# A change to a kernel

A Trainium2 kernel in Tile. Each change is traced through the code before it is run; then its result is given, and at the end why.

## The inputs

From the reference program:

~~~python
D_MODEL = 1024
BATCH = 1
SEQ = 1024
DEPTH = 2
DEC_BATCH = 8
DEC_SEQ = 8
PAST_LEN = 512
PAGE_SIZE = 128
N_META = 16
N_A_LAYERS = DEPTH // 2
N_B_LAYERS = DEPTH - N_A_LAYERS
H_A = 8
DK_A = D_MODEL // (2 * H_A)
DV_A = D_MODEL // H_A
CHUNK_A = 64
GATE_CAP = 15.0
H_B = 16
DH_B = D_MODEL // H_B
Q_BLOCK = 128
D_FF = -(-8 * D_MODEL // (3 * 256)) * 256
EPS = 1e-6
kernel_name = 'fox_mlstm_yoco_step'
_drawn_inputs = setup_inputs
def setup_inputs(seed: int = 0) -> dict:
    key = jax.random.key(seed)
    ks = jax.random.split(key, 32)
    f32 = jnp.float32
    n_pages = PAST_LEN // PAGE_SIZE
    n_phys = (DEC_BATCH * n_pages * 5) // 4
    HK, HV, HD = H_A * DK_A, H_A * DV_A, H_B * DH_B
    def nrm(k, shape, scale=1.0):
        return jax.random.normal(k, shape, f32) * scale
    def gain(k, shape):
        return 1.0 + 0.05 * jax.random.normal(k, shape, f32)
    page_table = jax.random.permutation(ks[8], n_phys)[:DEC_BATCH * n_pages].reshape(DEC_BATCH, n_pages).astype(jnp.int32)
    return {
        'x_prompt': nrm(ks[0], (BATCH, SEQ, D_MODEL)),
        'x_sample': nrm(ks[1], (DEC_BATCH, DEC_SEQ, D_MODEL)),
        'state_C': nrm(ks[2], (N_A_LAYERS, DEC_BATCH, H_A, DK_A, DV_A), 0.5),
        'state_n': nrm(ks[3], (N_A_LAYERS, DEC_BATCH, H_A, DK_A), 0.5),
        'state_m': nrm(ks[4], (N_A_LAYERS, DEC_BATCH, H_A)),
        'cache_k': nrm(ks[5], (n_phys, PAGE_SIZE, H_B, DH_B)),
        'cache_v': nrm(ks[6], (n_phys, PAGE_SIZE, H_B, DH_B)),
        'cache_logf': jax.nn.log_sigmoid(3.0 + nrm(ks[7], (n_phys, PAGE_SIZE, H_B))),
        'page_table': page_table,
        'meta_tokens': nrm(ks[9], (N_META, D_MODEL)),
        'norm_a': gain(ks[10], (N_A_LAYERS, D_MODEL)),
        'w_in_a': nrm(ks[11], (N_A_LAYERS, D_MODEL, 2 * HK + 2 * HV + 2 * H_A), D_MODEL ** -0.5),
        'b_ig_a': nrm(ks[12], (N_A_LAYERS, H_A), 0.5),
        'b_fg_a': 3.0 + nrm(ks[13], (N_A_LAYERS, H_A), 0.5),
        'mh_norm_a': gain(ks[14], (N_A_LAYERS, H_A, DV_A)),
        'w_out_a': nrm(ks[15], (N_A_LAYERS, HV, D_MODEL), HV ** -0.5),
        'norm_kv': gain(ks[16], (D_MODEL,)),
        'w_kvf': nrm(ks[17], (D_MODEL, 2 * HD + H_B), D_MODEL ** -0.5),
        'b_fg_b': 3.0 + nrm(ks[18], (H_B,), 0.5),
        'k_norm_b': gain(ks[19], (DH_B,)),
        'norm_b': gain(ks[20], (N_B_LAYERS, D_MODEL)),
        'w_qo_b': nrm(ks[21], (N_B_LAYERS, D_MODEL, HD + D_MODEL), D_MODEL ** -0.5),
        'q_norm_b': gain(ks[22], (N_B_LAYERS, DH_B)),
        'w_out_b': nrm(ks[23], (N_B_LAYERS, HD, D_MODEL), HD ** -0.5),
        'norm_ffn': gain(ks[24], (DEPTH, D_MODEL)),
        'w_gate_up': nrm(ks[25], (DEPTH, D_MODEL, 2 * D_FF), D_MODEL ** -0.5),
        'w_down': nrm(ks[26], (DEPTH, D_FF, D_MODEL), D_FF ** -0.5),
        'norm_final': gain(ks[27], (D_MODEL,)),
    }
def setup_inputs(seed=0):
    import zlib
    import numpy as np
    out = dict(_drawn_inputs(seed))
    spreads = {}
    factors = {'cache_logf': 2.945, 'norm_b': 8.0, 'q_norm_b': 8.0}
    for name, (base, spread) in spreads.items():
        noise = np.random.default_rng([zlib.crc32(name.encode()), seed]).standard_normal(out[name].shape)
        drawn = base * np.exp(spread * noise) if base else spread * noise
        out[name] = __import__('jax').numpy.asarray(drawn.astype(out[name].dtype))
    for name, factor in factors.items():
        out[name] = (out[name] * factor).astype(out[name].dtype)
    return out
~~~

## The kernel

This version passes the check below. Parts that the changes do not touch are left out, as marked.

~~~python
from contextlib import ExitStack
from itertools import chain
import concourse.bass as bass
import concourse.tile as tile
from concourse import mybir
from concourse.masks import make_identity
F32 = mybir.dt.float32
F32R = mybir.dt.float32r
I32 = mybir.dt.int32
AF = mybir.ActivationFunctionType
ALU = mybir.AluOpType
AX = mybir.AxisListType
PSUM = bass.MemoryType.PSUM
DRAM = bass.MemoryType.DRAM
P = 128
# ... lines 16 to 19 left out
NM = 16
SEQ = 1024
T0 = NS + NM
T = T0 + SEQ
NP = NM + SEQ
TT = [(0, T0)] + [(T0 + P * i, T0 + P * (i + 1)) for i in range(SEQ // P)]
NT = len(TT)
# ... lines 27 to 31 left out
HA, DK, DV = 8, 64, 128
# ... lines 33 to 50 left out
LAYERS = (Columns(NM, 0), Columns(0, NM))
# ... lines 52 to 58 left out
        self.both = [(cut(slots[2 + i]), cut(slots[6 + i])) for i in range(4)]
# ... lines 60 to 69 left out
    def sums(self, x, engine=None):
# ... lines 71 to 82 left out
class TwoNorms:
    def __init__(self, net, H, a, g, pp, Tx):
        self.net, self.y1, self.y2, self.g, self.pp, self.T = net, H[a], H[a + 1], g, pp, Tx
        self.x, self.s, self.r = net.X[a + 1], a + 1, net.nr
        self.lo, self.hi = slice(0, 4), slice(4, 8)
# ... lines 88 to 105 left out
    def second_a(self):
        lo, hi, y2 = self.lo, self.hi, self.y2
        self.net.nc.scalar.copy(self.T[1][0], self.y1[:, self.lo])
        self.sub(y2[:, lo], y2[:, hi], y2[:, lo])
    def second_b(self):
        net = self.net
        net.nc.scalar.copy(self.x[0][:, self.lo], self.y2[:, self.lo])
# ... lines 113 to 115 left out
    def second_c(self):
        for z, t in enumerate(self.t2):
            self.net.nc.scalar.copy(self.T[2][0][:, 2 * z : 2 * z + 2], t)
        self.low(self.x[1][:, self.lo], self.y2[:, self.lo], self.x[0][:, self.lo])
    def second_d(self):
        for z, t in enumerate(self.t2):
            self.low(self.T[2][1][:, 2 * z : 2 * z + 2], t, self.T[2][0][:, 2 * z : 2 * z + 2])
        self.net.nc.scalar.copy(self.x[0][:, self.hi], self.y2[:, self.hi])
    def third_a(self):
        for z, t in enumerate(self.t2):
            ks = slice(4 + 2 * z, 6 + 2 * z)
# ... lines 127 to 129 left out
    def third_c(self):
        self.net.nc.scalar.copy(self.T[4][0], self.y1[:, self.hi])
# ... lines 132 to 141 left out
class Net:
    def __init__(self, ctx, tc, I, O):
        self.ctx, self.tc, self.nc, self.I, self.O = ctx, tc, tc.nc, I, O
# ... lines 145 to 152 left out
    def mm3(self, ps, sh, sl, mh, ml, first, last):
        mm = self.nc.tensor.matmul
        mm(ps, sh, mh, start=first, stop=False)
        mm(ps, sh, ml, start=False, stop=False)
        mm(ps, sl, mh, start=False, stop=last)
    def consts(self):
        nc, I = self.nc, self.I
# ... lines 160 to 162 left out
        self.ident = c.tile([P, P], F32, name="ident")
        make_identity(nc, self.ident)
# ... lines 165 to 173 left out
        with self.pool("g0") as gp, self.pool("g0p", space=PSUM) as pp:
# ... lines 175 to 178 left out
            nc.tensor.transpose(ps, rows, self.ident[:8, :8])
            nc.vector.tensor_copy(self.gain[:, G_A : G_A + 8], ps)
    def gains(self, rows):
        nc, I = self.nc, self.I
        for at, src, n in (
            (G_F, I["norm_ffn"].rearrange("l d -> (l d)"), 16), (G_KV, I["norm_kv"], 8), (G_B, I["norm_b"][0], 8),
            (G_FIN, I["norm_final"], 8), (G_MH, I["mh_norm_a"][0].rearrange("h d -> (h d)"), 8),
        ):
# ... lines 187 to 190 left out
    def load_w(self, pieces, g=None, nk=KT, keep=None, later=None, to=None):
# ... lines 192 to 212 left out
        if g is None:
            nc.scalar.copy(hi, raw)
# ... lines 215 to 223 left out
    def split(self, src, hi, lo):
        self.nc.scalar.copy(hi, src)
# ... lines 226 to 258 left out
        at = [(w, k) for w, a, b in zip(parts, ks, ks[1:]) for k in range(b - a)]
# ... lines 260 to 268 left out
    def place(self, nm):
        self.turn[nm] += 1
        SL = self.cols.SL
        a = ("ns", "nq", "nf").index(nm) * 2 * SL + self.turn[nm] % 2 * (SL if nm != "nf" else 4)
        return self.sq[:, a : a + (SL if nm != "nf" else 4)]
    def add_sq(self, H, t, m, sp, x, late=KT - 1):
# ... lines 275 to 294 left out
    def root(self, t, pp, **kw):
# ... lines 296 to 303 left out
        f = self.place("nf")[:NR]
        nc.scalar.activation(f[:, :NC], ps[:NR, :NC], AF.Sqrt, scale=1.0 / D, bias=self.eps[:NR])
        return [ps, f]
    def diag(self, st):
# ... lines 308 to 311 left out
        nc.vector.tensor_tensor(out=d, in0=self.ident[:NR, :NR].unsqueeze(1).broadcast_to([NR, NC, NR]),
                                in1=f[:, :NC].unsqueeze(2).broadcast_to([NR, NC, NR]), op=ALU.mult)
        st.append(d)
    def spread(self, st, r):
# ... lines 316 to 318 left out
        nc.scalar.copy(r, ps[:, :SL])
# ... lines 320 to 324 left out
    def norm_jobs(self, H, t, g, r, pp=None):
# ... lines 326 to 328 left out
        def scaled(z):
            ks = slice(2 * z, 2 * z + 2)
# ... lines 331 to 338 left out
            nc.scalar.copy(xh[:, ks], y)
        def low(z):
            ks = slice(2 * z, 2 * z + 2)
            nc.vector.tensor_tensor(out=xl[:, ks], in0=ys.pop(z), in1=xh[:, ks].bitcast(F32), op=ALU.subtract)
        def product(k):
            if k < KT:
                y = ys[k] = pp.tile([P, 512], F32, name=self.uid("npy"), tag="n")[:, :SL]
                nc.vector.tensor_tensor(out=y, in0=H[t][:, k], in1=r, op=ALU.mult)
                nc.scalar.copy(xh[:, k], y)
# ... lines 348 to 361 left out
    def run(self):
        nc, tc, I, O, ctx = self.nc, self.tc, self.I, self.O, self.ctx
# ... lines 364 to 368 left out
        with ExitStack() as c1:
# ... lines 370 to 373 left out
            with ExitStack() as c2:
                vp = c2.enter_context(self.pool("vH"))
                vt = vp.tile([P, NT * HA * (DV + 1)], F32, name="vA")
                heads = self.phase_a(vt)
                SL = self.cols.SL
                H = [vt[:, KT * a : KT * b].rearrange("p (k n) -> p k n", k=KT) for a, b in self.cols.TS]
                raws = [tuple(vt[:, b : b + KT * P].rearrange("p (k n) -> p k n", k=KT) for b in (a, a + KT * P))
                        for a in (0, KT * SL)]
                self.nr = vt[:, KT * T : KT * T + SL]
                self.w2 = vt[:, :1024].rearrange("p (k n) -> p k n", k=2)
# ... lines 384 to 409 left out
    def mlp(self, H, raws, w, l, heads=None, cb=None):
# ... lines 411 to 414 left out
        self.sums = {}
        with self.pool(self.uid("nsp")) as sp, self.pool(self.uid("npp"), bufs=2, space=PSUM) as pn:
            self.ny = lambda nm: sp.tile([P, 2, SL], F32, name=nm, tag="ny", bufs=3)
# ... lines 418 to 420 left out
            self.sq = sp.tile([P, 4 * SL + 8], F32, name=f"sq{l}")
            self.turn = {"ns": 0, "nq": 0, "nf": 0}
# ... lines 423 to 428 left out
            with ExitStack() as c:
                fixed.enter_context(self.tc.manual_schedule(engines={E.PE}))
                wp = c.enter_context(self.pool(self.uid("wo")))
                pp = c.enter_context(self.pool(self.uid("po"), bufs=4, space=PSUM))
# ... lines 433 to 458 left out
                def unit(t, m, x):
                    ps = pp.tile([P, 512], F32, name=self.uid("pops"), tag="po")
# ... lines 461 to 468 left out
                    self.add_sq(H, t, m, sp, x, KT - 1 if t < 2 else KT - 3)
# ... lines 470 to 540 left out
            with cw if not cb else ExitStack(), turned:
                each = lambda t, m, x: self.add_sq(H, t, m, sp, x, KT - 4)
# ... lines 543 to 554 left out
def values_a(self, v, kp, gates, w_in, c3):
    nc, I = self.nc, self.I
# ... lines 557 to 562 left out
    with ExitStack() as cw, self.pool("ppA0", bufs=4, space=PSUM) as pp:
# ... lines 564 to 566 left out
        rr, ss = (xr.tile([P, NT], F32, name=nm, bufs=1) for nm in ("rr", "ss"))
# ... lines 568 to 618 left out
        def high(i):
            nc.scalar.copy(xh[:, :, TT[i][0] : TT[i][1]], hr[i][0][:, :, : size(i)])
        def low(i):
            at = slice(*TT[i])
# ... lines 623 to 635 left out
        def turn(i):
            n = size(i)
            for g in range(2):
                ps = xps[i, g] = tp.tile([P, 4, P], F32, name=self.uid("xps"), tag="xps")
                for k in range(4):
                    f = 4 * g + k
                    nc.tensor.transpose(ps[:, k, :n], xin[i][:n, f * P : (f + 1) * P], self.ident[:n, :n])
        def halves(i):
            n, (t0, t1) = size(i), TT[i]
            for g in range(2):
                ks = slice(4 * g, 4 * g + 4)
# ... lines 647 to 653 left out
        def squares(i):
            n = size(i)
            x = xin.pop(i)[:n]
            nc.scalar.activation(x, x, AF.Square, accum_out=ss[:n, i : i + 1])
            nc.scalar.activation(rr[:n, i : i + 1], ss[:n, i : i + 1], AF.Sqrt, scale=1.0 / D, bias=self.eps[:n])
# ... lines 659 to 674 left out
        for i in range(NT + LAG):
# ... lines 676 to 705 left out
            if i == 7:
                ps = tp.tile([P, 4, P], F32, name="gpsF", tag="xps").rearrange("p a b -> p (a b)")
                nc.tensor.transpose(ps[:, : NG - G_F], rows, self.ident[: NG - G_F, : NG - G_F])
# ... lines 709 to 738 left out
        after = None
# ... lines 740 to 771 left out
def phase_a(self, vt):
    nc, I, O = self.nc, self.I, self.O
# ... lines 774 to 777 left out
    v = lambda i: vt[:, i * HA * (DV + 1) : (i + 1) * HA * (DV + 1)].rearrange("p (h d) -> p h d", h=HA)
# ... lines 779 to 876 left out
    nc, I = self.nc, self.I
# ... lines 878 to 889 left out
def cache_prep(self, lp, cs, lt, on, pp, tag):
    nc = self.nc
    ps = pp.tile([P, 512], F32, name="csps", tag=tag)
    for n in range(NPG):
        nc.tensor.transpose(ps[:, n * P : n * P + P], lp[:, n].rearrange("p b h -> p (b h)"), self.ident)
    nc.scalar.activation(lt, ps, AF.Copy, scale=-1.0)
    nc.gpsimd.memset(on, 1.0)
    nc.vector.tensor_tensor_scan(cs, on, lt, 0.0, ALU.mult, ALU.add)
    nc.vector.tensor_copy(self.clast, cs[:, PAST - 1 : PAST])
    for q in range(NQ):
        nc.gpsimd.dma_start(self.csE.rearrange("b (h q) k -> q b h k", q=NQ)[q].rearrange("b h k -> (b h) k"), cs)
@_add(Net)
def rec_prep(self, kp, gates, rp, pp):
    nc, I, O = self.nc, self.I, self.O
    tm, den, ssq = self.fin
    if True:
# ... lines 906 to 935 left out
        nc.gpsimd.affine_select(out=cap0[:, NS:], in_=cap0[:, NS:], compare_op=ALU.is_ge, fill=NEG, base=-NS,
                                pattern=[[0, NM]], channel_multiplier=1)
# ... lines 938 to 947 left out
        if True:
# ... lines 949 to 955 left out
            for dst, src in ((li, gates[:, :, :8]), (lf, lf_)):
                yield
                for q in range(3):
# ... lines 959 to 962 left out
                    for i in range(i0, i0 + 3):
                        t0, t1 = TT[i]
                        nc.tensor.transpose(ps[:, t0 - base : t1 - base], src[: t1 - t0, i, :],
                                            self.ident[: t1 - t0, : t1 - t0])
                    nc.scalar.copy(dst[:, base:end], ps[:, : end - base])
# ... lines 968 to 973 left out
            for s in range(NB):
                c = slice(s * NQ, (s + 1) * NQ)
# ... lines 976 to 1002 left out
            for g in ((0,), (1, 2, 3, 4), (5, 6, 7, 8)):
                L = TT[g[0]][1] - TT[g[0]][0]
                ps = pp.tile([P, 4, 104], F32, name=self.uid("tps"), tag="r")
                for x, i in enumerate(g):
                    nc.tensor.transpose(ps[:L, x], stk[:, TT[i][0] : TT[i][1]], self.ident[:104, :104])
# ... lines 1008 to 1016 left out
def recurrence(self, kp, rec, v, qkD, fill, gate):
    nc, I, O = self.nc, self.I, self.O
# ... lines 1019 to 1025 left out
    C = self.C
    E = mybir.EngineType
    with ExitStack() as cr, self.pool("recAp", bufs=2, space=PSUM) as pp:
# ... lines 1029 to 1034 left out
        with self.pool("sampA") as sp:
            R = self.chunk_load(0, r0, *args)
            N = dict(eb=r0.tile([P, HA, P], F32, name="eb1", tag="eb", bufs=2))
            self.first_load(R, sp)
# ... lines 1039 to 1043 left out
            self.first_queries(R, sp)
# ... lines 1045 to 1050 left out
            self.chunk_out(0, R, r0, *args, den, ssq, f, sp)
            ahead = r0.tile([P, HA, P], F32, name="eb2", tag="eb", bufs=2)
            nc.gpsimd.dma_start(ahead, eD[:, TT[2][0] : TT[2][1]].partition_broadcast(P))
            self.first_states(R, sp, pp, v, wcS, bm, f, self.decay_steps(1, N, tm, cap), N)
# ... lines 1055 to 1110 left out
def last_state(self, C, pp, rp):
    nc, O = self.nc, self.O
    for a in range(2):
        cs = C[a * 64 : a * 64 + 64]
        nc.gpsimd.dma_start(O["p_C"][0, 0, a::2].rearrange("j k v -> k j v"), cs[:, :, :DV])
# ... lines 1116 to 1119 left out
    nc.tensor.transpose(ps[:4, :], n, self.ident)
# ... lines 1121 to 1145 left out
def first_load(self, R, sp):
    nc, I = self.nc, self.I
    W = 4 * 96 + 16
    qq = sp.tile([P, 512 + 2 * W], F32, name="qq")
    R["q2"] = qq[:, :512].rearrange("p (j z t) -> p j z t", z=2, t=NS)
    R["qms"] = [qq[:, 512 + z * W : 512 + z * W + W] for z in range(2)]
    R["y"] = [sp.tile([P, 2, DV], F32, name=f"y{g}") for g in range(4)]
    R["km"] = [sp.tile([T0, HA, 2, DK], F32, name="km0"),
               qq[:T0, : HA * P].rearrange("p (h a k) -> p h a k", h=HA, a=2)]
    R["jk"] = sp.tile([P, DV], F32, name="jk0")
    C0 = R["C0"] = sp.tile([P, 4, HA, DV + 1], F32, name="C0")
    n0 = R["n0"] = sp.tile([32, 2, DK], F32, name="n0")
# ... lines 1158 to 1163 left out
def first_sums(self, R, pp):
    nc = self.nc
    ps = pp.tile([P, 512], F32, name="n0p", tag="sps")
    nc.tensor.transpose(ps[:, :32], R["n0"].rearrange("p a k -> p (a k)"), self.ident[:32, :32])
# ... lines 1168 to 1183 left out
def chunk_scores(self, i, R, rp, pp, kp, C, v, qkD, eD, wD, tm, f):
# ... lines 1185 to 1188 left out
    for j in range(4):
        for g in range(2):
            r = slice(g * 64, g * 64 + 64)
# ... lines 1192 to 1199 left out
def chunk_keys(self, i, R, pp, tm):
# ... lines 1201 to 1204 left out
    for j in range(4):
        nc.tensor.transpose(kps[:L, j, :], qk[:, 4 + j, :L], self.ident)
# ... lines 1207 to 1211 left out
def first_queries(self, R, sp):
# ... lines 1213 to 1222 left out
def chunk_state(self, i, R, pp, kp, C, v, qkD, eD, wD, tm, wcP, f):
    nc = self.nc
    Cn, Cw = C[i % 2], C[2]
    s = slice(NS, T0) if i == 0 else slice(0, P)
    for z in range(2):
        js = slice(2 * z, 2 * z + 2)
# ... lines 1229 to 1233 left out
        if i == 0:
            nc.scalar.copy(Cn[:, js, :], ps)
# ... lines 1236 to 1241 left out
def chunk_out(self, i, R, rp, pp, kp, C, v, qkD, eD, wD, tm, den, ssq, f, sp=None, exp=None, then=None, between=None, after=None):
# ... lines 1243 to 1245 left out
    at, qw = R["eb"], R["qw"]
    W = 96
    nps = []
    def done(ps, g, hs):
        hx = slice(hs[0], hs[0] + 3, 2)
        nc.vector.tensor_copy(den[:L, i, hx], ps[:L, :, DV])
        if i == 0:
            y = R["y"][g]
            nc.scalar.copy(y[:L], ps[:L, :, :DV])
# ... lines 1255 to 1257 left out
        else:
            nc.scalar.copy(v(i)[:L, hx, :DV], ps[:L, :, :DV])
    new = lambda g: pp.tile([P, 2, DV + 1], F32, name=f"nps{i}{g}", tag="nps")
    def carried(ps, first):
        for x in range(2):
            for a in range(2):
                r, j = slice(a * 64, a * 64 + 64), x if first else 2 + x
                nc.tensor.matmul(ps[a][:L, x, :], qw[r, j, :], Cp[r, j, :], start=(first and x == 0),
                                 stop=(not first and x == 1), skip_group_check=True)
    if i == 0:
        for g, hs in enumerate(((0, 2), (4, 6), (1, 3), (5, 7))):
            f(4)
            ps = new(g)
            for x, h in enumerate(hs):
# ... lines 1272 to 1274 left out
                for a in range(2):
                    rr = slice(a * 64, a * 64 + 64)
# ... lines 1277 to 1322 left out
def first_states(self, R, sp, pp, v, wcS, bm, f, steps, N):
    nc, O = self.nc, self.O
    C0 = R["C0"]
    for j in range(4):
# ... lines 1327 to 1334 left out
        for h in range(HA):
            ps = pp.tile([P, DV + 1], F32, name=f"cs{j}{h}", tag="cps")
# ... lines 1337 to 1350 left out
    nn = sp.tile([P, 32], F32, name="nnS")
    nc.vector.tensor_copy(nn, C0[:, :, :, DV].rearrange("p j h -> p (j h)"))
    ps = pp.tile([P, P], F32, name="nnp", tag="cps")
    nc.tensor.transpose(ps[:32, :], nn, self.ident)
# ... lines 1355 to 1360 left out
def norm_heads(self, t, v, rp):
    nc = self.nc
    tm, den, ssq = self.fin
    g = slice(3 * t, 3 * t + 3)
# ... lines 1365 to 1382 left out
def gate_head(self, t, h, v, og, pp, tag):
# ... lines 1384 to 1388 left out
    for i in GRP[t]:
        t0, t1 = TT[i]
        nc.tensor.transpose(ps[:, t0 - g0 : t1 - g0], v(i)[: t1 - t0, h, :DV], self.ident[: t1 - t0, : t1 - t0])
# ... lines 1392 to 1395 left out
def ffn(self, H, l, weights, order, TA, pn, pair, each, early, end=None):
    nc, I = self.nc, self.I
# ... lines 1398 to 1406 left out
    with self.pool(f"ffn{l}") as fp, self.pool(f"ffnp{l}", space=PSUM) as pp:
# ... lines 1408 to 1416 left out
        bank = lambda nm: pp.tile([P, 512], F32, name=self.uid(nm), tag="d", bufs=6)
# ... lines 1418 to 1421 left out
        class Unit:
# ... lines 1423 to 1452 left out
            def m1_out(u, h):
                u.c[h] = place()
                nc.scalar.copy(u.c[h], u.ps[h, 1])
# ... lines 1456 to 1496 left out
        sums = [(j, c) for j in range(NC) for c in range(0, 512, P)]
# ... lines 1498 to 1522 left out
        runs = (((0, 1), range(7)),) if each else (((0, 1), range(5)), ((0,), (5, 6)), ((1,), (5, 6)))
# ... lines 1524 to 1614 left out
        with fixed(E.DVE, E.Activation):
# ... lines 1616 to 1676 left out
            tail = None if each else Tail(self, fp, bank, pn, fs0[:, 1024:])
# ... lines 1678 to 1686 left out
            def square(t, m):
# ... lines 1688 to 1690 left out
                elif t > 1:
                    tail.square(t, m)
# ... lines 1693 to 1695 left out
            for i, (hs, z, c) in enumerate(seq if each else seq[:-2]):
# ... lines 1697 to 1712 left out
                for m, h in [(m, h) for h in hs for m in range(4)] if apart else [(m, h) for m in range(4) for h in hs]:
                    ms = slice(m * P, m * P + P)
# ... lines 1715 to 1747 left out
                if not each and i == len(seq) - 4:
                    tail.gains()
                if not each and i == len(seq) - 3:
                    tail.second()
# ... lines 1752 to 1768 left out
            else:
                tail.finish(acc, [(wpart[i], hpart[i, 1]) for i in range(len(seq) - 2, len(seq))])
class Tail:
    def __init__(self, net, fp, bank, pn, place):
        self.net, self.bank, self.pn = net, bank, pn
        self.TT, self.TS = net.cols.TT, net.cols.TS
        self.at = self.TT[DONE[3][0]][0]
# ... lines 1776 to 1802 left out
    def turn(self, ps, i, k):
        self.net.nc.tensor.transpose(ps[:, k % 4 * P : k % 4 * P + P], self.net.H[:, k, slice(*self.TT[i])], self.net.ident)
# ... lines 1805 to 1845 left out
        sums = (self.sum, self.last)
# ... lines 1847 to 1850 left out
def final(self, t, fp, pools):
# ... lines 1852 to 1857 left out
    def turn(t0, t1, ps):
        for g in range(2):
            ps.append(pn.tile([P, 512], F32, name=self.uid("fin"), tag="n"))
            for k in range(4):
                nc.tensor.transpose(ps[g][: t1 - t0, k * P : k * P + P], self.H[:, 4 * g + k, t0:t1], self.ident)
    as_out = lambda g, a: a.rearrange("p (k n) -> p k n", k=out[g].shape[1])
    for i in DONE[t]:
# ... lines 1865 to 1879 left out
        for g in range(2):
            gs = slice(g * 512, g * 512 + 512)
# ... lines 1882 to 1889 left out
def first_values(self, H, pp, pn, begin):
# ... lines 1891 to 1894 left out
    for tiles in ((0, 1), (5,), (2, 3), (4,), (6, 7), (8,)):
        vs = self.ny(f"vf{tiles[0]}").rearrange("p k t -> p (k t)")[:, :512].rearrange("p (i d) -> p i d", i=2)
        for z, i in enumerate(tiles):
# ... lines 1898 to 1908 left out
            nc.scalar.copy(vs[:m, z], ps[:m, :256])
# ... lines 1910 to 1924 left out
        self.value_rows(vs[:, : len(tiles)], tiles[0], slice(0, 256))
# ... lines 1926 to 1945 left out
def value_scratch(self):
    scr = lambda n, s: self.dram.tile(s, F32, name=n)
    self.vD = scr("vD", [NP, D])
    self.vsD = scr("vsD", [NS, D])
@_add(Net)
def value_rows(self, t, i0, cs):
    O = self.O
    n = t.shape[1]
    flat = lambda a: a.rearrange("t h d -> t (h d)")
    for po, so in ((flat(O["p_v"][0]), flat(O["s_v"].rearrange("b t h d -> (b t) h d"))), (self.vD, self.vsD)):
        if i0 == 0:
            self.nc.gpsimd.dma_start(so[:, cs], t[:NS, 0, :])
            self.nc.gpsimd.dma_start(po[:NM, cs], t[NS:T0, 0, :])
        a = max(i0, 1)
        self.nc.gpsimd.dma_start(po[NM + (a - 1) * P : NM + (i0 + n - 1) * P, cs].rearrange("(i p) d -> p i d", p=P),
                                 t[:, a - i0 :, :])
@_add(Net)
def phase_b(self, ys, w7, cb):
    nc, I, O = self.nc, self.I, self.O
# ... lines 1965 to 1973 left out
    with self.pool("fb", bufs=2) as fp, self.pool("fbp", bufs=2, space=PSUM) as pp:
# ... lines 1975 to 1984 left out
        def out_rows(t, po, so, cs):
            nc.gpsimd.dma_start(so[:, cs], t[:NS, 0, :])
            nc.gpsimd.dma_start(po[:NM, cs], t[NS:T0, 0, :])
            nc.gpsimd.dma_start(po[NM:, cs].rearrange("(i p) d -> p i d", p=P), t[:, 1:, :])
        flat = lambda a: a.rearrange("t h d -> t (h d)")
        for c in (3, 1, 2):
            vs = fp.tile([P, NT, 256], F32, name=f"vst{c}", tag="vst")
            def evac(i, m, ps):
                nc.scalar.copy(vs[:m, i, :], ps[:m, :256])
                if c == 3:
                    nc.scalar.copy(lf[:m, i, :], ps[:m, 256:272])
            self.tm_proj([wkv[:, D + 256 * c : D + 256 * c + (272 if c == 3 else 256)]], G_KV, pp, "b", 4, evac,
                         parts=self.v3 if c == 3 else ())
            cs = slice(256 * c, 256 * c + 256)
            self.value_rows(vs, 0, cs)
# ... lines 2000 to 2009 left out
        for w, g, gi, dst, dstS in ((wkv, G_KV, 0, self.kD, self.kS), (wqo, G_B, 1, self.qD, self.qS)):
            gcol = gc[:, gi : gi + 1]
            for c in range(4):
                raw = fp.tile([P, NT, 256], F32, name=self.uid("raw"), tag="raw")
                nc.gpsimd.memset(raw[NS:, 0, :], 0.0)
                ss = fp.tile([P, NT, 4], F32, name=self.uid("ss"), tag="ss")
                nc.gpsimd.memset(ss, 1.0)
                def evac(i, m, ps):
                    nc.scalar.copy(raw[:m, i, :], ps[:m, :256])
                    sq = fp.tile([P, 256], F32, name=self.uid("sqb"), tag="sqb")
                    nc.scalar.activation(sq[:m], ps[:m, :256], AF.Square)
                    nc.vector.tensor_reduce(out=ss[:m, i, :], in_=sq[:m].rearrange("p (h d) -> p h d", d=DH),
                                            op=ALU.add, axis=AX.X)
                def turn(q, v4, c=c, raw=raw, gi=gi, gcol=gcol, dst=dst, dstS=dstS):
                    for hp in range(2):
# ... lines 2025 to 2028 left out
                        for i in GRP[q]:
                            t0, t1 = TT[i]
                            nc.tensor.transpose(ps[:, t0 - g0 : t1 - g0], raw[: t1 - t0, i, hp * P : hp * P + P],
                                                self.ident[: t1 - t0, : t1 - t0])
# ... lines 2033 to 2049 left out
                    if gi == 0 and q == 2:
                        out_rows(raw, flat(O["p_k"][0]), flat(O["s_k"].rearrange("b t h d -> (b t) h d")),
                                 slice(256 * c, 256 * c + 256))
                def then(q, raw=raw, ss=ss, turn=turn):
                    qs = slice(3 * q, 3 * q + 3)
                    nc.scalar.activation(ss[:, qs], ss[:, qs], AF.Sqrt, scale=1.0 / DH, bias=self.eps)
                    nc.vector.reciprocal(ss[:, qs], ss[:, qs])
                    v4 = raw[:, qs, :].rearrange("p i (h d) -> p (i h) d", d=DH)
                    nc.vector.tensor_tensor(out=v4, in0=v4, in1=ss[:, qs, :].rearrange(
# ... lines 2059 to 2072 left out
    with self.pool("spp") as sp, self.pool("sp2", bufs=2) as s2, self.pool("gb", bufs=3) as fp, \
# ... lines 2074 to 2092 left out
        with self.tc.manual_schedule(engines={mybir.EngineType.PE}):
            self.attend_sample(sk, sp, s2, pp, cq, ncn, masks, ys, gates())
# ... lines 2095 to 2098 left out
def forget(self, lf):
    nc, I, O = self.nc, self.I, self.O
    with self.pool("fg") as fp, self.pool("fgp", bufs=1, space=PSUM) as pp:
# ... lines 2102 to 2107 left out
        nc.gpsimd.dma_start(O["p_logf"][0, :NM], lf[NS:T0, 0, :])
        nc.gpsimd.dma_start(O["p_logf"][0, NM:].rearrange("(i p) h -> p i h", p=P), lf[:, 1:, :])
        yield
        lt = fp.tile([HB, T], F32, name="ltB")
        for q in range(3):
            ps = pp.tile([HB, 512], F32, name=f"fgps{q}", tag="fg")
            g0, g1 = TG[q]
            for i in GRP[q]:
                t0, t1 = TT[i]
                nc.tensor.transpose(ps[:, t0 - g0 : t1 - g0], lf[: t1 - t0, i, :], self.ident[: t1 - t0, : t1 - t0])
            nc.scalar.activation(lt[:, g0:g1], ps[:, : g1 - g0], AF.Copy, scale=-1.0)
        on = fp.tile([HB, NP], F32, name="onB")
# ... lines 2120 to 2125 left out
        for i in range(8):
            nc.tensor.transpose(ps[:, i, :], cn[:, NM + i * P : NM + (i + 1) * P], self.ident[:HB, :HB])
# ... lines 2128 to 2141 left out
def sample_prep(self, sp):
    nc, I, O = self.nc, self.I, self.O
    ln = sp.tile([P, NQ], F32, name="csn")
# ... lines 2145 to 2147 left out
    on = sp.tile([P, NQ], F32, name="cson")
    nc.gpsimd.memset(on, 1.0)
    cn = sp.tile([P, NQ], F32, name="cscn")
# ... lines 2151 to 2156 left out
    cq = sp.tile([P, NB], F32, name="cqS")
    ncn = sp.tile([P, NB, NS], F32, name="ncn")
    cnew = sp.tile([P, NB, NQ], F32, name="cnew")
# ... lines 2160 to 2177 left out
def sample_masks(self, sp):
    nc = self.nc
    dm = sp.tile([P, 4, DH], F32, name="dm")
# ... lines 2181 to 2188 left out
    for z in range(2):
        q = sp.tile([P, 8, 32], F32, name=f"qb{z}")
# ... lines 2191 to 2208 left out
def attend_sample(self, sk, sp, s2, pp, cq, ncn, masks, Y, fill):
    nc, I, O = self.nc, self.I, self.O
# ... lines 2211 to 2213 left out
    vn = sp.tile([NS, D], F32, name="vnS")
# ... lines 2215 to 2219 left out
    def load(b):
# ... lines 2221 to 2231 left out
        for z in range(2):
            r = slice(z * 64, z * 64 + 64)
# ... lines 2234 to 2237 left out
    def turn(b, n):
        R = rows[b]
        kT = R["kT", n] = early.pop(0) if early else s2.tile([P, 8, PAGE], F32, name=f"kT{b}{n}", tag="kT")
        for g in range(2):
            pk = pp.tile([P, 4, P], F32, name=f"ktp{b}{n}{g}", tag="kt")
            for j in range(4):
                nc.tensor.transpose(pk[:, j, :], R["kp"][n][:, (4 * g + j) * P : (4 * g + j + 1) * P], self.ident)
            (nc.scalar.copy if g else nc.vector.tensor_copy)(kT[:, 4 * g : 4 * g + 4, :], pk)
# ... lines 2246 to 2267 left out
    def turn_p(b):
        R = rows[b]
        s, pn = R["s"], R["pn"]
        pt = R["pt"] = s2.tile([P, 5, P], F32, name=f"ptS{b}", tag="ptS", bufs=1)
        ps = pp.tile([P, 4, P], F32, name=f"ptp{b}", tag="kt")
        for n in range(NPG):
            nc.tensor.transpose(ps[:, n, :], s[:, n * P : n * P + P], self.ident)
        nc.scalar.copy(pt[:, :4, :], ps)
        nc.tensor.transpose(pn[:NS, 64 : 64 + P], s[:, PAST:], self.ident)
        nc.vector.tensor_copy(pt[:NS, 4, :], pn[:NS, 64 : 64 + P])
    def product(b):
        R = rows[b]
        pt = R["pt"]
        po = R["po"] = pp.tile([P, 512], F32, name=f"po{b}", tag="po", bufs=1)
        for n in range(NPG + 1):
            for c in range(4):
                src, m = (R["vp"][n], P) if n < NPG else (vn, NS)
                nc.tensor.matmul(po[32 * c : 32 * c + 32, :256], pt[:m, n, 32 * c : 32 * c + 32],
                                 src[:, 256 * c : 256 * c + 256], start=(n == 0), stop=(n == NPG))
        od = s2.tile([P, 4, DH], F32, name=f"od{b}", tag="od", bufs=1)
        nc.vector.scalar_tensor_tensor(out=od, in0=po[:, :256].rearrange("p (x d) -> p x d", x=4), scalar=R["r"],
# ... lines 2289 to 2291 left out
    def out(b):
        po = rows[b]["po"]
        bs = slice(b * NQ, (b + 1) * NQ)
        nc.tensor.transpose(po[:DH, 256 : 256 + P], rows[b]["o1"], self.ident)
        ov = po[:DH, 256 : 256 + P].rearrange("d (j z q) -> d j z q", z=2, q=NQ)
# ... lines 2297 to 2314 left out
        if x == NB:
            f(4)
            turn_p(b)
            f(3)
            product(b)
            f(3)
            out(b)
            break
        load(x)
        f(2)
        turn(x, 0)
        f(2)
        turn(x, 1)
        f(2)
        turn_p(b)
        f(3)
        score(x, 0)
        product(b)
        score(x, 1)
        f(2)
        turn(x, 2)
        f(2)
        out(b)
        turn(x, 3)
        f(3)
        score(x, 2)
        score(x, 3)
        new_keys(x)
    for _ in fill:
        pass
KSPLIT = {1: (144,), 2: (272,), 3: (400,), 4: (272, 256), 5: (400, 256), 6: (400, 384), 7: (512, 400),
          8: (384, 384, 272)}
QG = (0, 3, 1, 2)
LEAD = 9
@_add(Net)
def attend_prompt(self, ys):
    nc, tc = self.nc, self.tc
    with self.pool("ap", bufs=1) as sp, self.pool("ap2", bufs=2) as s2, self.pool("app", bufs=2, space=PSUM) as pp:
        mask = sp.tile([P, P], F32, name="mneg")
        nc.gpsimd.memset(mask, 0.0)
        nc.gpsimd.affine_select(out=mask, in_=mask, compare_op=ALU.is_ge, fill=NEG, base=0, pattern=[[-1, P]],
                                channel_multiplier=1)
        tails = [sp.tile([P, P], F32, name=f"tail{x}") for x in range(2)]
        for x in tails:
            nc.gpsimd.memset(x, 0.0)
        w7f = [w.bitcast(F32).rearrange("p k n -> p (k n)") for w in self.w7]
        def last_gate():
            for t, (t0, t1) in enumerate(TG):
                n = t1 - t0
                ps = pp.tile([P, 1024], F32, name=f"og7{t}", tag="tp")
                xh, xl = self.XG[t]
                for k in range(KT):
                    self.mm3(ps[:, :n], *(w[:, k, :] for w in self.w7), xh[:, k, :], xl[:, k, :], k == 0, k == KT - 1)
                    yield
                s = (firstt.pop() if firstt else s2.tile([P, 2, 2, 256], F32, name=f"og7s{t}", tag="th", bufs=3)).rearrange(
                    "p a b q -> p (a b q)")
                nc.scalar.activation(s[:, :n], ps[:, :n], AF.Sigmoid)
                nc.gpsimd.dma_start(self.og2D[7, :, t0:t1], s[:, :n])
        def first_tile():
            og0 = w7f[1][:, : KT * NS].rearrange("p (k n) -> p k n", k=KT)
            nc.sync.dma_start(og0, self.og2D[:, :, :NS].rearrange("m p t -> p m t"))
            yield
            nc.vector.tensor_tensor(out=ys, in0=ys, in1=og0, op=ALU.mult)
            self.split(ys, *(x[:, :, NM:T0] for x in self.xs))
            yield
        heads = {}
        def place_k(hp, nm=None):
            if nm is None:
                return [place_k(hp, nm) for nm in ("qh", "kh", "kl", "ql")]
            return s2.tile([P, NP], F32R, name=f"{nm}_{hp}", tag=f"{nm}{hp % 2}", bufs=1)
        def place_c(hp):
            return s2.tile([P, 2, NP], F32, name=f"ncb_{hp}", tag=f"ncb{hp % 2}", bufs=1)
        def load_k(hp, e):
            kq = first.pop(hp, None) or place_k(hp)
            ncb = firstc.pop(hp) if hp in firstc else place_c(hp)
            for t, d in zip(kq, (self.qD[0], self.kD[0], self.kD[1], self.qD[1])):
                e.dma_start(t.bitcast(F32), d[hp])
            e.dma_start(ncb, self.cD[2 * hp : 2 * hp + 2].partition_broadcast(P))
            heads[hp] = (kq, ncb)
        def load_v(hp, e):
# ... lines 2395 to 2402 stand in the diff
                e.dma_start(og[g], self.og2D[hp, :, T0 + 256 * g : T0 + 256 * g + 256])
            vals[hp] = (vr, og)
        vals = {}
        more = {7: 72, 8: 200, 4: 88}
        row = lambda hp, qb, z: s2.tile([P, NM + P * qb + more.get(qb, 0)], F32, name=f"s{hp}_{qb}_{z}",
                                        tag=f"s{qb}")[:, : NM + P * qb]
        first, firstc, firsts = {}, {}, {}
        nd = s2.tile([P, 2, P], F32, name="nd0", tag="nd", bufs=4)
        firstv = [s2.tile([P, 9, P], F32, name="vr0", tag="vr")]
        firsto = [s2.tile([P, 256], F32, name="og0_0", tag="ogP", bufs=8)]
        first[1], firstc[1] = place_k(1), place_c(1)
        for qb in (6, 5, 7):
            firsts.update({(qb, z): row(0, qb, z) for z in range(2)})
        for qb in (3,):
            firsts.update({(qb, z): row(0, qb, z) for z in range(2)})
        smalls = {"sm": [P, 2, 2], "mx": [P, 2, 4], "nb": [P, 2], "r": [P, 2, 2]}
        firstm = {t: s2.tile(sh, F32, name=f"{t}f", tag=t, bufs=4) for t, sh in smalls.items()}
        firstm["rx"] = s2.tile([P, 2, 2, DH], F32, name="rxf", tag="rx")
        firstt = [s2.tile([P, 2, 2, 256], F32, name="th0", tag="th", bufs=3)]
        first[0] = [place_k(0, "qh")]
        for qb in (1, 2, 8):
            firsts.update({(qb, z): row(0, qb, z) for z in range(2)})
# ... lines 2425 to 2430 stand in the diff
            if x < len(blocks):
                hp, qb = blocks[x]
                d = diag[x] = s2.tile([P, 2, P], F32, name=f"nd{hp}_{qb}", tag="nd", bufs=4) if x else nd
                nk = NM + P * qb
                nc.gpsimd.tensor_tensor(out=d, in0=heads[hp][1][:, :, nk - P : nk],
                                        in1=mask.unsqueeze(1).broadcast_to([P, 2, P]), op=ALU.add)
        rows = {}
        def scores(hp, g):
            (qh, kh, kl, ql), ncb = heads[hp]
            sm = firstm.pop("sm", None)
            if sm is None:
                sm = s2.tile([P, 2, 2], F32, name=f"sm{hp}_{g}", tag="sm", bufs=4)
            ss = {}
            rows[hp, g] = (ss, sm)
            for u in range(2):
                qb = 2 * g + u + 1
                nk = NM + P * qb
                x = blocks.index((hp, qb))
                masked(x + 3)
                qs = slice(NM + P * (qb - 1), NM + P * qb)
                for z in range(2):
                    ss[z, u] = firsts.pop((qb, z)) if (qb, z) in firsts else row(hp, qb, z)
                mx = firstm.pop("mx", None)
                if mx is None:
                    mx = s2.tile([P, 2, 4], F32, name=f"mx{hp}_{qb}", tag="mx", bufs=4)
                at = c = 0
                for n in KSPLIT[qb]:
                    ps = [pp.tile([P, 512], F32, name=f"sp{hp}_{qb}_{c}_{z}", tag="sp", bufs=3) for z in range(2)]
                    for y, (a, b) in enumerate(((qh, kh), (qh, kl), (ql, kh))):
                        for z in range(2):
                            r = slice(z * 64, z * 64 + 64)
                            nc.tensor.matmul(ps[z][:, :n], a[r, qs], b[r, at : at + n], start=(y == 0), stop=(y == 2))
                    parts = [(0, n)] if at + n < nk else [(0, n - P), (n - P, n)]
                    for z in range(2):
                        for y, (o, e) in enumerate(parts):
                            nc.vector.tensor_tensor_reduce(
                                out=ss[z, u][:, at + o : at + e], in0=ps[z][:, o:e],
                                in1=diag[x][:, z] if y else ncb[:, z, at + o : at + e], scale=1.0,
                                scalar=mx[:, z, c + y - 1 : c + y] if c + y else NEG, op0=ALU.add, op1=ALU.max,
                                accum_out=mx[:, z, c + y : c + y + 1])
                    at += n
                    c += len(parts)
                    if at == nk:
                        nb = firstm.pop("nb", None)
                        if nb is None:
                            nb = s2.tile([P, 2], F32, name=f"nb{hp}_{qb}", tag="nb", bufs=4)
                        cq = self.cqP[:, qb - 1, 2 * hp : 2 * hp + 2]
                        nc.gpsimd.tensor_tensor(out=nb, in0=cq, in1=mx[:, :, c - 1], op=ALU.subtract)
                        nc.gpsimd.tensor_tensor(out=nb, in0=nb, in1=cq, op=ALU.subtract)
                        todo_exp.append((hp, g, ss, u, nb, sm))
                    yield
        def exps(n):
            for _ in range(n):
                _, _, ss, u, nb, sm = todo_exp.pop(0)
                for z in range(2):
                    nc.scalar.activation(ss[z, u], ss[z, u], AF.Exp, bias=nb[:, z : z + 1],
                                         accum_out=sm[:, u, z : z + 1])
        def units(hp, g):
            vr, og = vals[hp]
            ss, sm = rows[hp, g]
            tw = tails[QG.index(g) & 1]
            po = pp.tile([P, 512], F32, name=f"op{hp}_{g}", tag="op", bufs=1)
            nf = 2 * g + 1
            out = []
            for j0 in range(0, nf, 2):
                tail = j0 + 1 == nf
                hold = {}
                def turn(j0=j0, tail=tail, hold=hold):
                    pt = pp.tile([P, 2, 8, 64], F32, name=f"tp{hp}_{g}_{j0}", tag="tp")
                    th = s2.tile([P, 2, 2, 256], F32, name=f"th{hp}_{g}_{j0}", tag="th", bufs=3)
                    hold["th"] = th
                    hold["pt"] = pt
                    ts = [(z, u, j0 + x) for x in range(1 if tail else 2) for z in range(2) for u in range(2)]
                    if tail:
                        ts += [(z, 1, nf) for z in range(2)]
                    for y, (z, u, j) in enumerate(ts):
                        for h in range(2):
                            r = slice(h * 64, h * 64 + 64)
                            nc.tensor.transpose(pt[:, h, y], ss[z, u][r, j * P : j * P + P], self.ident[r, r])
# ... lines 2510 to 2522 stand in the diff
                        rx = hold["rx"] = firstm.pop("rx") if "rx" in firstm else s2.tile(
                            [P, 2, 2, DH], F32, name=f"rx{hp}_{g}", tag="rx")
                        nc.gpsimd.tensor_copy(rx, hold["r"].unsqueeze(3).broadcast_to([P, 2, 2, DH]))
                def prod(j0=j0, tail=tail, hold=hold):
                    th = hold["th"]
                    mm = nc.tensor.matmul
                    if tail:
                        hold["rs"] = [hold["pt"][:, 0, 6:], po[:, 256:384].rearrange("p (u q) -> p u q", u=2)]
                        for u in range(2):
                            for h, x in enumerate(hold["rs"]):
                                r = slice(h * 64, h * 64 + 64)
                                mm(x[:, u], hold["rx"][r, u].rearrange("p z d -> p (z d)"), self.ident[r, r],
                                   start=(h == 0 or j0 == 0), stop=True, is_transpose=True, skip_group_check=True)
                    ds = [slice(z * 64, z * 64 + 64) for z in range(2)]
                    for x in range(1 if tail else 2):
                        for z in range(2):
                            mm(po[ds[z], :256], vr[:, j0 + x, ds[z]], th[:, x, z], start=(j0 + x == 0), stop=False)
                    if not tail:
                        return
                    for z in range(2):
                        mm(po[ds[z], P:256], vr[:, nf, ds[z]], th[:, 1, 0, z * P : z * P + P], start=False, stop=False)
# ... lines 2544 to 2550 stand in the diff
                    for h, x in enumerate(hold["rs"]):
                        yh = y.rearrange("p (u h q) -> p h u q", u=2, h=2)[:, h]
                        nc.vector.tensor_tensor(out=yh, in0=x, in1=yh, op=ALU.mult)
                    c0 = T0 + 256 * g
                    xh, xl = (x[:, hp, c0 : c0 + 256] for x in self.xs)
                    nc.gpsimd.tensor_copy(xh, y)
                    nc.gpsimd.tensor_tensor(out=xl, in0=y, in1=xh.bitcast(F32), op=ALU.subtract)
                out.append((turn, prod))
            return out
        groups = [(hp, g) for hp in range(8) for g in QG]
        nu = sum(g + 1 for _, g in groups)
        ns = sum(len(KSPLIT[2 * g + 1]) + len(KSPLIT[2 * g + 2]) for _, g in groups)
        def pieces():
            for hp, g in groups:
                if g == QG[1] and hp < 7:
                    load_k(hp + 1, nc.sync)
                yield from scores(hp, g)
        E = mybir.EngineType
        with tc.manual_schedule(engines={E.PE, E.DVE, E.Activation, E.Pool}):
            tile0 = first_tile()
            load_k(0, nc.sync)
            load_v(0, nc.sync)
            for x in range(3):
                masked(x)
            todo, gate = pieces(), last_gate()
            made = 0
            def ahead(slot):
                nonlocal made
                while made < ns and made < LEAD + slot * ns / (2 * nu):
                    next(todo, None)
                    made += 1
                    if slot == 0:
                        for _ in range(3):
                            next(gate, None)
                        exps(len(todo_exp) - 1)
            late = None
            slot = 0
            todo_exp = []
            for hp, g in groups:
                us = None
                for k in range(g + 1):
                    n = len(todo_exp)
                    ahead(slot)
                    if slot == 0:
                        for _ in gate:
                            pass
                    if us is None:
                        us = units(hp, g)
                        m = sum(x[:2] == (hp, g) for x in todo_exp)
                        if m:
                            m = max(y for y, x in enumerate(todo_exp) if x[:2] == (hp, g)) + 1
                        exps(m)
                        n = max(n - m, 0)
                    us[k][0]()
                    exps(n)
                    ahead(slot + 1)
                    if late:
                        late()
                    late = us[k][1]
                    slot += 2
                    if g == QG[1] and k == 2 and hp < 7:
                        load_v(hp + 1, nc.sync)
                if (hp, g) in groups[4:6]:
                    next(tile0)
            late()
_INS = ["x_prompt", "x_sample", "state_C", "state_n", "state_m", "cache_k", "cache_v", "cache_logf", "page_table",
        "meta_tokens", "norm_a", "w_in_a", "b_ig_a", "b_fg_a", "mh_norm_a", "w_out_a", "norm_kv", "w_kvf", "b_fg_b",
        "k_norm_b", "norm_b", "w_qo_b", "q_norm_b", "w_out_b", "norm_ffn", "w_gate_up", "w_down", "norm_final"]
_OUTS = [("y_prompt", (1, 1024, 1024)), ("y_sample", (8, 8, 1024)), ("p_C", (1, 1, 8, 64, 128)),
         ("p_n", (1, 1, 8, 64)), ("p_m", (1, 1, 8)), ("p_k", (1, 1040, 16, 64)), ("p_v", (1, 1040, 16, 64)),
         ("p_logf", (1, 1040, 16)), ("s_C", (1, 8, 8, 64, 128)), ("s_n", (1, 8, 8, 64)), ("s_m", (1, 8, 8)),
         ("s_k", (8, 8, 16, 64)), ("s_v", (8, 8, 16, 64)), ("s_logf", (8, 8, 16))]
def body(tc, I, O):
    with ExitStack() as ctx:
        Net(ctx, tc, I, O).run()
def kernel(**inputs):
    import numpy as _np
    import concourse.bacc as _bacc
    from concourse import mybir as _mybir
    from concourse.bass_utils import run_bass_kernel_spmd as _run
    nc = _bacc.Bacc("TRN2", target_bir_lowering=False, num_devices=1, dynamic_dma_scratch_size=4096)
    arrays, I, O = {}, {}, {}
# ... lines 2633 to 2635 left out
        I[name] = nc.dram_tensor(f"in_{name}", a.shape, _mybir.dt.from_np(a.dtype), kind="ExternalInput").ap()
# ... lines 2637 to 2642 left out
~~~

## The check

Each version is built for the chip and then run in the instruction-level simulator with its race detector on. The run must end, and the outputs must be finite and agree with the reference within bounds. A version can fail by a data race, a semaphore race, a deadlock, NaN or inf, wrong values, a read of memory that it has not written, or a refusal by the build. The simulator fills memory that was never written with NaN and refuses most reads of bytes that still belong to an earlier tile. Tile gives a tile its slot at its first write; tiles of one tag take their slots in the order in which the code first writes them, while other ready work may be reordered; a deadlock over slots is found when the kernel is built. The race detector takes semaphore waits and drains, with what follows from them, as order. Queue order serves between TensorE's matmuls and transposes, except in the row-tile case below; on another engine it does not order a compute instruction's write after an earlier compute instruction's read, whatever the distance. It also counts as data races, when nothing orders them, two engines on one PSUM bank and 32-partition quadrant, reads included; two matmuls from different row tiles of one tiling mode into one bank and quadrant; and two Pool instructions in which different Q7 cores both read or both write the same 16 partitions, the cores being counted from each operand's start partition. A wait on an engine's compute instruction covers its earlier compute instructions. Most reads of SBUF or PSUM bytes last written under another tensor's name are refused, padding included.

## Change 1, to the kernel above

~~~diff
--- before.py
+++ after.py
@@ -2395,8 +2395,7 @@
             cs = slice(hp * P, hp * P + P)
             vr = firstv.pop() if hp == 0 else s2.tile([P, 9, P], F32, name=f"vr{hp}", tag="vr")
             e.dma_start(vr[:, :8, :], self.vD[: 8 * P, cs].rearrange("(j p) d -> p j d", p=P))
-            nc.gpsimd.memset(vr[:, 8, :], 0.0)
-            e.dma_start(vr[:NM, 8, :], self.vD[8 * P :, cs])
+            e.dma_start(vts[hp % 2][LAST], self.vD[NM:, cs].rearrange("(j p) d -> p j d", p=P)[LAST])
             og = {}
             for g in QG:
                 og[g] = firsto.pop() if firsto else s2.tile([P, 256], F32, name=f"og{hp}_{g}", tag="ogP", bufs=8)
@@ -2425,6 +2424,10 @@
         first[0] += [place_k(0, nm) for nm in ("kh", "kl", "ql")]
         firsts.update({(4, z): row(0, 4, z) for z in range(2)})
         firstc[0] = place_c(0)
+        LAST = slice(P - NM, P)
+        vts = [sp.tile([P, 8, P], F32, name=f"vt{x}") for x in range(2)]
+        for x in vts:
+            nc.gpsimd.memset(x, 0.0)
         blocks = [(hp, 2 * g + u + 1) for hp in range(8) for g in QG for u in range(2)]
         diag = {}
         def masked(x):
@@ -2510,13 +2513,12 @@
                     if tail:
                         for z in range(2):
                             for u in range(2):
-                                nc.tensor.matmul(pt[:NM, 1, 6 + z, u * 32 : u * 32 + 32],
-                                                 ss[z, u][64:, (nf + u) * P : (nf + u) * P + NM],
-                                                 self.ident[64:, 96:], start=True, stop=True)
+                                e = (nf + u) * P + NM
+                                nc.tensor.transpose(pt[:, z, 6 + u], ss[z, u][64:, e - P : e], self.ident[64:, 64:])
                     n = len(ts)
                     nc.scalar.copy(th.rearrange("p x z (u h q) -> p h (x z u) q", h=2, q=64)[:, :, :n], pt[:, :, :n])
                     if tail:
-                        nc.scalar.copy(tw[:NM], pt[:NM, 1, 6:].rearrange("p a q -> p (a q)"))
+                        nc.scalar.copy(tw[96:].rearrange("p (z u q) -> p z u q", z=2, u=2), pt[96:, :, 6:, 32:])
                         hold["r"] = firstm.pop("r") if "r" in firstm else s2.tile([P, 2, 2], F32, name=f"r{hp}_{g}",
                                                                                   tag="r", bufs=4)
                         nc.vector.reciprocal(hold["r"], sm)
@@ -2544,7 +2546,7 @@
                     for u in range(2):
                         for z in range(2):
                             c = (2 * z + u) * 32
-                            mm(po[ds[z], u * P + 96 : u * P + P], vr[:, nf + u, ds[z]], tw[:, c : c + 32],
+                            mm(po[ds[z], u * P + 96 : u * P + P], vts[hp % 2][:, nf + u - 1, ds[z]], tw[:, c : c + 32],
                                start=False, stop=(u == 1))
                     y = og[g]
                     nc.vector.tensor_tensor(out=y, in0=po[:, :256], in1=y, op=ALU.mult)
~~~

### Trace

1. The diff, hunk by hunk.
- Hunk 1 (`load_v`): the Pool memset of `vr[:, 8, :]` and the DMA into `vr[:NM, 8, :]` go. One DMA into partitions 112..127 of `vts[hp % 2]` comes, from `self.vD[NM:, cs]`.
- Hunk 2: `LAST = slice(112, 128)`; two SBUF tiles `vt0`, `vt1` of [128, 8, 128] fp32 in pool `sp` (bufs 1), each zeroed once on Pool.
- Hunk 3 (`turn`, tail): four matmuls into `pt[:NM, 1, 6 + z, ...]` become four transposes into `pt[:, z, 6 + u]`; the ScalarE copy fills `tw[96:]` from `pt[96:, :, 6:, 32:]` instead of `tw[:NM]`.
- Hunk 4 (`prod`, tail): the stationary operand becomes `vts[hp % 2][:, nf + u - 1, ds[z]]`.

2. Keys in the tail. Query block qb has `nk = NM + P * qb` keys. With `nf = 2 * g + 1`, u=0 has qb = nf and u=1 has qb = nf+1. Then `e = (nf + u) * P + NM` equals nk for that row, so the slice `e - P : e` stays inside `row`: qb=1 gives 16..143, qb=4 gives 400..527, qb=8 gives 912..1039. After the transpose, partition p holds key e-128+p; partitions 112..127 hold keys (nf+u)·128 .. +15, the keys the old matmul took. All columns were written by `tensor_tensor_reduce` in `scores` and `Exp` in `exps`.

3. Values. `vD` is [1040, 1024]; `vD[NM:]` has 1024 rows, and element (p, j) is row 16 + 128j + p. For p = 112..127 that is rows 128(j+1) .. 128(j+1)+15. With j = nf+u-1 these are rows 128(nf+u) .. +15, matching step 2. j runs 0 (g=0, u=0) to 7 (g=3, u=1), inside the 8 blocks; the last row is 16+896+127 = 1039. The DMA moves 16 partitions × 8 runs of 512 bytes, each element named once.

4. Do extra keys leak in? `tw[96:]` also receives partitions 96..111, keys e-32..e-17, finite probabilities already counted by the full blocks. They meet `vts[96:112]`, which only the memset writes, so they add zero. `tw[:96]` keeps the zero of `nc.gpsimd.memset(x, 0.0)` on `tails`, and `vts[:112]` is zero: no NaN enters the 128-row contraction.

5. Columns of `tw`. The view `p (z u q)` with z=2, u=2 gives q=32 and offset (2z+u)·32, equal to `c` in `prod`. The source `pt[96:, :, 6:, 32:]` is [32, 2, 2, 32] with dims (bank=z, slot=u, column); columns 32..63 are queries 96..127, matching `po[..., u * P + 96 : u * P + P]`. A start at partition 96 is a quadrant start for both operands. All bytes read were written by the four new transposes.

6. `vr[:, 8]` is now unwritten. The remaining reads are `vr[:, j0 + x]` with j0+x ≤ nf-1 ≤ 6 and `vr[:, nf]` with nf ≤ 7. Block 8 is never read.

7. Reuse of `vts`. `load_v(hp + 1)` is traced at g=3, k=2 of pair hp. The last reader of `vts[(hp+1) % 2]` is the final `prod` of pair hp-1, traced as `late()` in the first slot of (hp, 0), hence earlier. Readers of pair hp use the other tile; the final `prod` of hp runs before `load_v(hp + 2)`. The DMA overwrites bytes of one tile that PE read, and Tile tracks that write-after-read, and the write after the memset, on the tile. `LAST` and `vts` are bound before `load_v(0, nc.sync)` is called. Growth is 8 KiB per partition; the pool totals are left out, so no sum can be formed.

8. PSUM layout of `pt`. [128, 2, 8, 64] fp32 is 2 × 2048 bytes: index h is the bank. The main loop writes `pt[:, h, y]` from `ss[r]` with `r = slice(h * 64, ...)`: bank 0 from row tile 0, bank 1 from row tile 64. In the tail `ts` has 4+2 = 6 entries, so slots 0..5 are used and 6, 7 are free in both banks. In `prod`, h=0 writes `pt[:, 0, 6:]` from row tile 0, and h=1 goes to `po`. The passing tail matmuls read rows 64.. and wrote bank 1 only. Bank 0 was thus written by row tile 0 alone.

9. The new transposes read `ss[z, u][64:, ...]` with `self.ident[64:, 64:]`: 64 rows from partition 64, 128 output partitions, the same shape and so the same tiling mode as the main transposes. For z=0 they write `pt[:, 0, 6]` and `pt[:, 0, 7]`: bank 0, all four quadrants, from row tile 64. PE order in the first group (hp=0, g=0, j0=0, tail): ... y=5 h=0 (bank 0, tile 0), y=5 h=1 (bank 1, tile 64), then z=0 u=0 (bank 0, tile 64). Does anything order it after y=5 h=0? The columns are disjoint (slot 5 against slot 6), so there is no data dependency; the ScalarE copy of `pt` comes after all of them; two TensorE instructions get queue order only from Tile. The Trainium skill, "PSUM — Partial Sum Buffer", states that different row tiles cannot access one bank at the same time, that software must synchronise them, and that such writes into one bank and quadrant were measured to collide. The check denies queue order across row tiles. Any wait carried by the new transpose concerns ScalarE's `Exp` or the slot release, both traced before this turn's transposes, so none follows from the completion of y=5 h=0. The pair is unordered in every tail `turn`.

10. z=1 writes `pt[:, 1, 6 + u]` from row tile 64 into a bank that holds only row-tile-64 writes, so queue order serves there.

11. The later write in `prod`, `mm(x[:, u], ...)` into `pt[:, 0, 6:]` from row tile 0, overwrites what z=0 wrote. The copy into `tw` now reads those bytes, so the matmul waits on that ScalarE read, which itself waited on the transposes; this pair is ordered through the waits. `start=True` for h=0 overwrites, and nothing accumulates in `pt`.

12. Readers of `pt`: both copies in `turn` are on ScalarE, after all PE writes of the turn; the DVE read of `hold["rs"][0]` follows the `rs` matmuls, which follow the copies. The `tw` rewrite, two groups later, follows the earlier PE reads through Tile's tile tracking, with `QG.index(g) & 1` alternating 0, 1, 0, 1.

13. Weighing. Indices, zeros and first writes (steps 2 to 7) close, so values would be right if the writes were ordered. The build could refuse on the extra 8 KiB, which the printed lines cannot show. The fault in step 9 is certain on every schedule: a row-tile-64 transpose lands in bank 0 of `pt` two instructions after a row-tile-0 transpose into the same bank and quadrants, with only queue order between them. The race detector is expected to report it at the first tail turn, group (0, 0).

Verdict before the run: it fails with a data race (chance of passing: 9 in 100).

### Result

The version failed with a data race.

~~~text
PsumBankConflict: PSUM bank conflict (core 0): PE WRITE(tp0_0_0_20813) and the earlier PE WRITE(tp0_0_0_20813) both use PSUM bank 5, partitions 0-31, and nothing orders them: the earlier instruction is PE instruction #13130 and engine PE is only synchronized with PE instructions through #13103. PSUM collision: two Tensor Engine matmuls from different row tiles (stationary operands at SBUF partitions 0 and 64, tiling mode 64x128) write the same PSUM bank quadrant (partitions 0-127 and 0-127) without ordering. The PE array runs different row tiles of one tiling mode concurrently; on trn2 this is NRT error 1004 (PSUM_COLLISION) at 4 or more fp32 columns per matmul and silently wrong sums at 1-2 columns.
Prior Instruction I-20825 :  PE Matmult out=[dt.float32@tp0_0_0_20813_set+320:[[1024, 128], [1, 64]]] in=[dt.float32@ident_60_set:[[128, 64], [1, 64]], dt.float32@s0_2_1_20549_set+128:[[272, 64], [1, 128]]] start_tensor_calc=True stop_tensor_calc=True is_transpose=True tile_size=(64, 128) tile_position=(0, 0) 
Current Instruction I-20827 :  PE Matmult out=[dt.float32@tp0_0_0_20813_set+384:[[1024, 128], [1, 64]]] in=[dt.float32@ident_60_set+8256:[[128, 64], [1, 64]], dt.float32@s0_1_0_20546_set+9232:[[144, 64], [1, 128]]] start_tensor_calc=True stop_tensor_calc=True is_transpose=True tile_size=(64, 128) tile_position=(64, 0) 
~~~

## Trying a fix

Step 9 found it: prior `+320` is slot 5 of bank 0 from row tile 0, current `+384` is slot 6 from row tile 64, PE ordered only through #13103. All four tail results must fit bank 1's slots 6 and 7, so each may take 32 columns.

~~~diff
--- before.py
+++ after.py
@@ -2515,9 +2515,10 @@
                             for u in range(2):
                                 e = (nf + u) * P + NM
-                                nc.tensor.transpose(pt[:, z, 6 + u], ss[z, u][64:, e - P : e], self.ident[64:, 64:])
+                                nc.tensor.matmul(pt[:, 1, 6 + z, u * 32 : u * 32 + 32], ss[z, u][64:, e - P : e],
+                                                 self.ident[64:, 96:], start=True, stop=True)
                     n = len(ts)
                     nc.scalar.copy(th.rearrange("p x z (u h q) -> p h (x z u) q", h=2, q=64)[:, :, :n], pt[:, :, :n])
                     if tail:
-                        nc.scalar.copy(tw[96:].rearrange("p (z u q) -> p z u q", z=2, u=2), pt[96:, :, 6:, 32:])
+                        nc.scalar.copy(tw[96:], pt[96:, 1, 6:].rearrange("p a q -> p (a q)"))
                         hold["r"] = firstm.pop("r") if "r" in firstm else s2.tile([P, 2, 2], F32, name=f"r{hp}_{g}",
                                                                                   tag="r", bufs=4)
~~~

Four 32-column products fill exactly the 128 free columns of bank 1, where every write comes from row tile 64; bank 0 returns to row tile 0. `ident[64:, 96:]` picks queries 96 to 127, and the copied order gives offset (2z+u)·32, as `prod` reads. `start=True` clears bits, but nothing accumulates in `pt`. The SBUF total is unchanged from a version that built. A fault hidden behind the first conflict, perhaps around `vts`, is the remaining risk, judged small. Chance of passing: 90 in 100.

The patched version passed the check.

The run confirms that the conflict is gone and none was hidden behind it; the patched version was not run on a chip. The patch cures the fault: bank 0 of `pt` again takes its writes from row tile 0 alone and bank 1 from row tile 64 alone, without added order. It gives up the transposes of hunk 3 for identity matmuls, but keeps the slices of 128 keys and `vts`. "must fit bank 1's slots 6 and 7" is too strong: a wait between the two writes would also serve.

## Why change 1 failed

The deciding rule is in the message and in the Trainium skill, "PSUM — Partial Sum Buffer": row tiles of one tiling mode must not write one bank and quadrant unordered, whatever the columns. Before the change, the tail matmuls wrote `pt[:NM, 1, 6 + z, ...]`, which lies in the bank of row tile 64.

At 64 columns per write a chip would likely raise error 1004 when the two overlap (not run).

The trace in hindsight. Step 9 decided it, on the bank-to-row-tile map of step 8, and named the pair in the message: y=5 h=0, then z=0 u=0, group (0, 0).

Step 7 left the space total open, the pool sizes being left out; the run reached the simulator, so the extra 8 KiB fits. Step 9 rested on the builder adding no wait between the two transposes, which the message confirms. The run stopped at the first tail turn, so steps 11 and 12 were not put to the test there. The patched version keeps the `vts` load and the `e - P : e` slices, and its pass supports steps 2 to 4, 6 and 7 in the simulator.

To carry over. When a change moves the PSUM output of a matmul or transpose that runs in a row tile of 64 or 32 rows, list for each bank and quadrant the start partition of the SBUF operands of every TensorE writer. Writes from different row tiles of one tiling mode into one bank and quadrant need an order beyond the queue's, even on disjoint columns.
